# A change to a kernel

A Trainium2 kernel in raw Bass. Each change is traced through the code before it is run; then its result is given, and at the end why.

## The inputs

From the reference program:

~~~python
D_MODEL = 1024
BATCH = 1
SEQ = 256
DEPTH = 2
CHUNK = 64
HEAD_DIM = 64
SSM_WIDTH = D_MODEL // 4
ATT_WIDTH = (D_MODEL - SSM_WIDTH) // 2
RET_WIDTH = D_MODEL - SSM_WIDTH - ATT_WIDTH
ATT_HEADS = ATT_WIDTH // HEAD_DIM
RET_HEADS = RET_WIDTH // HEAD_DIM
IN_COLS = 3 * ATT_WIDTH + 4 * RET_WIDTH + SSM_WIDTH
ATT_LEFT_CHUNKS = 8
ATT_BAND = (ATT_LEFT_CHUNKS + 1) * CHUNK
REL_CLIP = 256
ROPE_BASE = 10000.0
SSM_GROUP = 16
SSM_GROUPS = SSM_WIDTH // SSM_GROUP
SSM_STATE = 64
PEER_HEADS = 8
PEER_TOPK = 16
PEER_NKEYS = 128
PEER_QDIM = 256
PEER_N = PEER_NKEYS * PEER_NKEYS
PEER_BLOCK = 128
EPS = 1e-6
kernel_name = 'hybrid_streaming_encoder_block'
~~~

## The kernel

This version passes the check below. Parts that the changes do not touch are left out, as marked.

~~~python
import math
from contextlib import ExitStack
import numpy as np
import concourse.bass as bass
from concourse import mybir
F32 = mybir.dt.float32
F32R = mybir.dt.float32r
U32 = mybir.dt.uint32
BF16 = mybir.dt.bfloat16
ALU = mybir.AluOpType
ACT = mybir.ActivationFunctionType
AX = mybir.AxisListType
P = 128
L = 2
D = 1024
T = 256
KT = D // P
TT = T // P
CHUNK = 64
HD = 64
NH = 6
AW = NH * HD
# ... lines 23 to 31 left out
NE = NK
EPS = 1e-6
NEG = -1e30
MT_FIRST, MT_LAST = (0, 1, 2, 6, 7), (3, 4, 5)
MT_AT = dict(zip(MT_FIRST + MT_LAST, (0, 256, 512, 768, 1024, 1536, 1792, 2048)))
# ... lines 37 to 39 left out
TWO_PI_HI = 6.28125
TWO_PI_LO = 2.0 * math.pi - 6.28125
# ... lines 42 to 47 stand in the diff
NM = NE - AHEAD
AHEAD_TILE = 82
# ... lines 50 to 55 left out
C_BADA, C_NMIX, C_NFFN, C_GAIN, C_D, C_LRE, C_LIM, C_LDT = 0, 48, 56, 64, 72, 74, 82, 90
C_ALL = 98
SH1, SC1, G1, SH2, SC2, G2 = range(6)
def trunk(nc, xT, c, cols, fcol, w_ada, w_in, w_out, w_q, w_glu, rel_bias, b_re, b_im, c_re, c_im,
          subkeys, u_tab, v_tab, ident_c, iota_c, decay_c, rope_c, perm_c, mask_c, outT):
    ctx = ExitStack()
    with ctx:
        base = 16512
        def at(name, floats, shape, dt=F32):
            return nc.alloc_sbuf_tensor_at(name, shape, dt, offset=base + 4 * floats)
        def sem(name):
            return ctx.enter_context(nc.semaphore(name))
        WT = at("gates_T", 0, [P, NE, T])
        HT = at("h_T", 0, [P, KT, T])
# ... lines 70 to 84 left out
        DEC0 = at("decay_0", 14848, [P, NH, T])
        DEC1 = at("decay_1", 16384, [P, NH, P])
# ... lines 87 to 92 left out
        MT = at("merged_T", 21504, [P, KT, T])
# ... lines 94 to 115 left out
        X = at("x_T", 32768, [P, KT, T])
# ... lines 117 to 142 left out
        RING = at("weight_ring", 34816, [P, 4, D])
        CBN = at("next_cond", 4096, [P, D])
        RAWU = [at(f"u_ahead_{a}", 2560 if a == 10 else 19200 + 1024 * a, [P, KT, P]) for a in range(A_TOP)]
        GEA = at("gelu_ahead", 29440, [P, A_TOP, T])
        H32 = at("h_fp32", 45056, [P, KT, T])
        RAWG = (at("u_ahead_even", 43008, [P, KT, P]), RING[:, 3, :].rearrange("p (k n) -> p k n", n=P))
        GEG = at("gelu_ahead_late", 44032, [P, 4, T])
        GER = at("gelu_back", 5120, [P, AHEAD, T])
        GHA = at("gated_ahead_hi", 10240, [P, AHEAD, T], F32R)
        GLA = at("gated_ahead_lo", 15360, [P, AHEAD, T], F32R)
# ... lines 153 to 159 stand in the diff
        WQL = at("w_q_lo", 40960, [P, 2, KT, P], F32R)
        OHA = at("onehot_gate", 38912, [P, 4, 4, P])
# ... lines 162 to 170 left out
        COLS = at("cols", 52480, [P, L, C_ALL])
        FCOL = at("final_gain", 52680, [P, KT])
        MODS = [at("mod", 52688, [P, 6, KT]), at("next_mod", 53072, [P, 6, KT])]
        AMP = at("amp", 52736, [P, KT])
        MASK = at("masks", 52944, [P, 10])
        SM = at("softmax_stat", 52752, [P, 4, 12])
# ... lines 177 to 185 left out
        PS = ctx.enter_context(nc.psum_tensor("ps", [P, 8, 512], F32))
        ps = PS[:, :, :].rearrange("p b n -> p (b n)")
        in_x = sem("x_loaded")
        in_cols = sem("cols_loaded")
        in_small = sem("gain_and_masks_loaded")
# ... lines 191 to 197 stand in the diff
        in_ring = [sem(f"ring_loaded_{i}") for i in range(4)]
        out_done = sem("out_done")
# ... lines 200 to 210 left out
        rstd_mm = sem("rstd_spread")
        std_done = sem("std_done")
# ... lines 213 to 222 stand in the diff
        rot_mm = sem("rot_product")
        rot_done = sem("rotated_done")
# ... lines 225 to 243 left out
        cf_done = sem("cf_done")
        sy_mm = sem("ssm_y_product")
        sy_in = sem("ssm_y_sum")
        sy_gelu = sem("ssm_gelu_done")
        glu_mm = sem("glu_product")
# ... lines 249 to 255 stand in the diff
        ks_mm = sem("key_scores_product")
        ks_ev = sem("key_scores_taken")
# ... lines 258 to 286 left out
        g_hi = sem("gated_hi_done")
        g_ready = sem("gated_split")
# ... lines 289 to 295 stand in the diff
        kept_rest = sem("last_gelu_ahead_stored")
        kept_late = [sem(f"late_gelu_ahead_stored_{a}") for a in range(4)]
# ... lines 298 to 308 left out
        NSTREAM = IN_TILES + KT + 16
        assert NSTREAM % 4 == 3
        def ring_pos(l, n):
            full, slot = (NSTREAM + 1) // 4 + NM // 2, n % 4
            return slot, 16 * (l * full - (l if slot == 3 else 0) + n // 4 + 1)
        def expert_pos(l, v, b):
            full, slot = (NSTREAM + 1) // 4 + NM // 2, 2 * v + b
# ... lines 316 to 325 stand in the diff
            for l in range(L):
# ... lines 327 to 330 left out
                def stream(n):
                    slot, value = ring_pos(l, n)
                    if n >= 4:
                        m = n - 4
                        if m < TILE_OUT:
                            g, a = divmod(m - 14, 3)
                            if m < 14:
                                sp.wait_ge(proj_mm, l * N_PROJ + m + 1)
                            elif a < 2:
                                sp.wait_ge(wide_mm, l * 6 + 2 * g + a + 1)
                            else:
                                sp.wait_ge(proj_mm, l * N_PROJ + 16 + 2 * g)
                        elif m < TILE_Q:
                            sp.wait_ge(wo_mm, l * KT + m - TILE_OUT + 1)
# ... lines 345 to 352 left out
                    sp.dma_start(RING[:, slot, :], src).then_inc(in_ring[slot], 16)
                if l == 0:
                    sp.dma_start(COLS[:, :, :], cols).then_inc(in_cols, 16)
                    sp.dma_start(IOTA[:, :], iota_c).then_inc(in_iota, 16)
                    sp.dma_start(CB[:, :], bass.AP(c.tensor, 0, [[0, P], [1, D]])).then_inc(in_c, 16)
                    for m in range(4):
                        ada(m)
                    sp.dma_start(X[:, :, :], xT.rearrange("(k p) t -> p k t", p=P)).then_inc(in_x, 16)
# ... lines 361 to 365 left out
                def ahead_late(i):
                    sp.dma_start(RAWG[i % 2][:, :, :], u_tab[l, NM + A_TOP + i].rearrange("p (k n) -> p k n", n=P)).then_inc(
# ... lines 368 to 372 left out
                sp.dma_start(CRAW[:, 0, :, :], c_re[l]).then_inc(in_ssm, 16)
# ... lines 374 to 381 stand in the diff
                m = 16
                for n in range(4, NSTREAM):
                    if n == TILE_Q:
# ... lines 385 to 397 stand in the diff
                        slot, _ = expert_pos(l, v, e)
                        last = NSTREAM - 1 - (NSTREAM - 1 - slot) % 4
                        if slot == 3:
                            break
                        sp.wait_ge(wq_split, l * 16 + last - TILE_Q + 1)
                        sp.dma_start(RING[:, slot, :], (v_tab if v else u_tab)[l, e]).then_inc(in_ring[slot], 16)
# ... lines 404 to 407 left out
                sp.wait_ge(ahead_gelu, l * AHEAD + A_TOP)
                sp.dma_start(KEPT[l, :, 8:A_TOP, :], GEA[:, 8:A_TOP, :]).then_inc(kept_rest, 16)
                for i in range(A_GATE):
                    sp.wait_ge(ahead_mm, l * AHEAD + A_TOP + i + 1)
                    if i + 2 < A_GATE:
                        ahead_late(i + 2)
                    elif i % 2:
                        sp.dma_start(RING[:, 3, :], v_tab[l, 1]).then_inc(in_ring[3], 16)
                    sp.wait_ge(ahead_gelu, l * AHEAD + A_TOP + i + 1)
                    sp.dma_start(KEPT[l, :, A_TOP + i, :], GEG[:, i % 4, :]).then_inc(kept_late[i % 4], 16)
                def expert_tile(e, b):
                    sp.wait_ge(u_split, e + (l * NM + 1))
                    sp.dma_start(RING[:, b, :], u_tab[l, e + 2]).then_inc(in_ring[b], 16)
                    sp.wait_ge(v_split, e + (l * NE + 1))
                    sp.dma_start(RING[:, 2 + b, :], v_tab[l, e + 2]).then_inc(in_ring[2 + b], 16)
# ... lines 423 to 431 left out
                def back(e):
                    a = e - FETCH_TILE
                    if a == 0:
                        sp.wait_ge(g_prod, l * NM + FETCH_TILE)
# ... lines 436 to 441 left out
                if l == 0:
                    sp.wait_ge(g_prod, 20)
                    sp.dma_start(CBN[:, :], bass.AP(c.tensor, 0, [[0, P], [1, D]])).then_inc(in_c, 16)
# ... lines 445 to 458 left out
                sp.wait_ge(g_prod, l * NM + 101)
                for a in range(AHEAD):
                    if a == 4:
                        sp.wait_ge(g_prod, (l + 1) * NM)
                        sp.dma_start(IOTA[:, :], iota_c).then_inc(in_iota, 16)
                        sp.dma_start(IDENT[:, :], ident_c).then_inc(in_const, 16)
                    if a >= TAIL_RING:
                        sp.wait_ge(v_split, l * NE + NM + a - TAIL_RING + 1)
                    sp.dma_start(RAWV[a % TAIL_RING][:, :], v_tab[l, NM + a]).then_inc(in_tail[a % TAIL_RING], 16)
                sp.wait_ge(v_used, (l + 1) * NE)
            for half in range(2):
                k = half * KT // 2
                sp.wait_ge(normed, 2 * L * KT + k + KT // 2)
                sp.dma_start(outT.rearrange("(k p) t -> p k t", p=P)[:, k:k + KT // 2, :],
                             HT[:, k:k + KT // 2, :]).then_inc(out_done, 16)
            sp.wait_ge(out_done, 32)
        @block.tensor
        def _(pe):
            mm = nc.tensor.matmul
            def sum_squares(n, ks=range(KT)):
                pe.wait_ge(ones_ready, n // 2 + 1)
                bank = 4 * (n % 2)
# ... lines 481 to 491 left out
            for l in range(L):
# ... lines 493 to 495 left out
                def tile(n):
                    slot, value = ring_pos(l, n)
                    if n not in loaded:
# ... lines 499 to 513 stand in the diff
                        g, a = divmod(n - 14, 3)
                        w = tile(n)
                        if a == 0:
                            pe.wait_ge(proj_ev, l * N_PROJ + 13 + 2 * g)
                        for t in range(TT):
# ... lines 519 to 521 left out
                            if a == 2:
                                last.then_inc(proj_mm, 1)
                        if a < 2:
                            last.then_inc(wide_mm, 1)
                def ssm_input(u):
                    if u:
                        pe.wait_ge(bu_ev, 2 * l + 1)
                        pe.wait_ge(proj_ev, l * N_PROJ + 2)
                    else:
                        pe.wait_ge(bt_done, l + 1)
                        pe.wait_ge(proj_ev, l * N_PROJ + 1)
# ... lines 533 to 538 left out
                def ssm_output(u):
                    if u == 0:
                        pe.wait_ge(cf_done, l + 1)
# ... lines 542 to 559 left out
                pe.wait_ge(proj_ev, l * N_PROJ + 8)
# ... lines 561 to 573 left out
                pe.wait_ge(proj_ev, l * N_PROJ + 14)
# ... lines 575 to 602 left out
                pe.wait_ge(proj_ev, l * N_PROJ + 18)
# ... lines 604 to 618 left out
                for part, ks in enumerate((MT_FIRST, MT_LAST)):
                    pe.wait_ge(merged, 2 * l + part + 1)
                    for k in ks:
                        for t in range(TT):
# ... lines 623 to 634 stand in the diff
                pe.wait_ge(in_sub, 16 * (l + 1))
                def key_scores(n):
# ... lines 637 to 640 left out
                    for t in range(TT):
                        last = mm(PS[:, 6 + n % 2, t * P:(t + 1) * P], QT[:, n % 2, t * P:(t + 1) * P],
# ... lines 643 to 649 stand in the diff
                        pe.wait_ge(ahead_gelu, l * AHEAD + a - 1)
                    for k in range(KT):
                        last = mm(PS[:, 2 + a % 2, 0:T], RAWU[a][:, k, :], H32[:, k, :], start=(k == 0), stop=(k == KT - 1))
# ... lines 653 to 699 left out
                def ahead_step(i, k):
                    if k == 0:
                        pe.wait_ge(in_late[i % 2], 16 * (len(range(i % 2, A_GATE, 2)) * l + i // 2 + 1))
                        pe.wait_ge(ahead_gelu, l * AHEAD + A_TOP + i - 1)
# ... lines 704 to 738 left out
                def add_ahead(a):
                    if a == 0:
                        pe.wait_ge(ahead_split, (l + 1) * AHEAD)
                    pe.wait_ge(v_split, l * NE + NM + a + 1)
# ... lines 743 to 773 left out
        def _(pool):
            nc.gpsimd.memset(ZERO4[:, :], 0.0).then_inc(zeros_ready, 1)
            pool.wait_ge(zeros_ready, 1)
            gp = nc.gpsimd
            steps = [0]
            def step(ins):
                steps[0] += 1
# ... lines 781 to 786 stand in the diff
                    for half in range(2):
# ... lines 788 to 793 stand in the diff
                gp.memset(CFIM[:, :, :], 0.0)
                gp.tensor_tensor(CTMP[:, 0, :, :], CRAW[:, 0, :, :], bc(13), ALU.mult)
                gp.tensor_tensor(CTMP[:, 1, :, :], CRAW[:, 1, :, :], bc(14), ALU.mult)
                gp.tensor_tensor(CTMP[:, 2, :, :], CRAW[:, 0, :, :], bc(14), ALU.mult)
                step(gp.tensor_tensor(CTMP[:, 3, :, :], CRAW[:, 1, :, :], bc(13), ALU.mult))
                gp.tensor_tensor(CTMP[:, 0, :, :], CTMP[:, 0, :, :], CTMP[:, 1, :, :], ALU.subtract)
                step(gp.tensor_tensor(CTMP[:, 2, :, :], CTMP[:, 2, :, :], CTMP[:, 3, :, :], ALU.add))
                for n, (cf, sign) in enumerate(((CFRE, 1.0), (CFIM, -1.0))):
                    for g in range(2):
# ... lines 803 to 808 stand in the diff
                    gp.tensor_tensor(WQL[:, n % 2, :, :], RING[:, slot, :].rearrange("p (k n) -> p k n", n=P),
                                     WQH[:, n % 2, :, :].bitcast(F32), ALU.subtract).then_inc(wq_split, 1)
                def copy_keys(b, tok):
                    nc.gpsimd.tensor_tensor(KEY4[:, b, 0:4], SELT[:, 1, bass.ds(tok, 4)], ZERO4[:, :], ALU.add).then_inc(key_copied, 1)
# ... lines 813 to 849 left out
        def _(act):
            fn = nc.scalar.activation
            def w_q_high(l, n):
                slot, value = ring_pos(l, TILE_Q + n)
                act.wait_ge(in_ring[slot], value)
                fn(WQH[:, n % 2, :, :], RING[:, slot, :].rearrange("p (k n) -> p k n", n=P), ACT.Copy).then_inc(wq_hi, 1)
            def norm(n):
                for k in range(KT):
# ... lines 858 to 861 left out
                    fn(SQ[:, k, :], X[:, k, :], ACT.Square).then_inc(squared, 1)
                act.wait_ge(var_done, n + 1)
                fn(RS[:, :], RS[:, :], ACT.Sqrt).then_inc(std_done, 1)
                if n % 2:
                    w_q_high(n // 2, 1)
            def shift(n, which):
                for k in range(KT):
                    act.wait_ge(normed, n * KT + k + 1)
                    fn(HT[:, k, :], HT[:, k, :], ACT.Identity, bias=MODS[n // 2][:, which, k:k + 1]).then_inc(h_done, 1)
            for l in range(L):
                def ssm_exp(l, n):
# ... lines 873 to 875 left out
                    else:
                        fn(SV[:, 0, :], COLS[:, l, C_LDT:C_LDT + ST], ACT.Exp).then_inc(ssm_x, 1)
                def ssm_sine(l):
                    act.wait_ge(ssm_a, 3 * l + 1)
                    fn(SV[:, 6, :], SV[:, 5, :], ACT.Sin)
                    fn(SV[:, 7, :], SV[:, 5, :], ACT.Sin, scale=0.5).then_inc(ssm_s, 1)
                def trig(l, u, step):
                    cos, sin = TRIG[l][u]
                    if step == 0:
                        act.wait_ge(ssm_a, 3 * l + 2 + u)
                        fn(cos[:, :, :], sin[:, :, :], ACT.Sin, scale=0.5).then_inc(act_step, 1)
                    elif step == 1:
                        act.wait_ge(act_step, 4 * l + 2 * u + 1)
                        fn(sin[:, :, :], sin[:, :, :], ACT.Sin)
                    elif step == 2:
                        fn(cos[:, :, :], cos[:, :, :], ACT.Square).then_inc(act_step, 1)
                    else:
                        act.wait_ge(act_step, 4 * l + 2 * u + 2)
                        fn(cos[:, :, :], cos[:, :, :], ACT.Copy, scale=-2.0, bias=1.0).then_inc(ssm_s, 1)
                if l == 0:
# ... lines 896 to 900 left out
                    fn(CB[:, :], CB[:, :], ACT.Silu).then_inc(cond_done, 1)
# ... lines 902 to 907 stand in the diff
                         + [(QA[:, :, a, :], None) for a in range(3)] + [(KA[:, a, :], 1.0) for a in range(3)]
                         + [(o[:, t, :], 1.0) for o in (VA, VR, GR) for t in range(TT)])
                def taken(j):
                    o, scale = place[j]
                    act.wait_ge(proj_mm, l * N_PROJ + j + 1)
                    if scale is None:
                        for parity in range(2):
                            last = fn(o[:, parity, :], PS[:, 5 + j % 3, 0:T], ACT.Copy, scale=MASK[:, 6 + parity:7 + parity])
# ... lines 916 to 928 stand in the diff
                act.wait_ge(glu_mm, l + 1)
                fn(ZG[:, :, :], PS[:, 3:5, SW:2 * SW], ACT.Sigmoid).then_inc(glu_gate, 1)
                for j in range(14, 16):
                    taken(j)
                act.wait_ge(att_sub, l + 1)
                fn(SAB[:, :], SAB[:, :], ACT.Exp).then_inc(att_exp, 1)
                taken(16)
# ... lines 936 to 954 stand in the diff
                    act.wait_ge(normed, (2 * l + 1) * KT + k + 1)
                    fn(HH[:, k, :], HT[:, k, :], ACT.Identity, bias=MODS[l][:, SH2, k:k + 1]).then_inc(h_hi, 1)
                for k in range(KT):
                    last = fn(H32[:, k, :], HT[:, k, :], ACT.Identity, bias=MODS[l][:, SH2, k:k + 1])
# ... lines 959 to 962 left out
                for n in range(16):
# ... lines 964 to 966 left out
                    fn(QT[:, n % 2, :], PS[:, 4 + n % 2, 0:T], ACT.Copy).then_inc(q_ev, 1)
# ... lines 968 to 978 left out
                fn(SELT[:, :, :].rearrange("p a (t k) -> p a t k", t=TT), PS[:, 0:TT, 0:3 * P].rearrange("p t (a k) -> p a t k", a=3),
                   ACT.Copy).then_inc(pickt, 1)
# ... lines 981 to 985 left out
                def gates(c, i, tok):
                    act.wait_ge(w_mm, l * 64 + i * 8 + c + 1)
                    fn(WT[:, :, tok:tok + 4], PS[:, c % 4, :].rearrange("p (t i) -> p i t", t=4), ACT.Copy).then_inc(w_ev, 1)
                def gelu_late(i):
                    act.wait_ge(ahead_mm, l * AHEAD + A_TOP + i + 1)
# ... lines 991 to 1006 left out
                def u_high(e, b, i):
                    slot, n = expert_pos(l, 0, b)
                    act.wait_ge(in_ring[slot], i * 16 + n * 16)
                    return fn(UH[:, b, :, :], RING[:, slot, :].rearrange("p (k n) -> p k n", n=P), ACT.Copy).then_inc(u_hi, 1)
                def v_high(e, b, i):
                    slot, n = expert_pos(l, 1, b)
                    act.wait_ge(in_ring[slot], i * 16 + n * 16)
                    return fn(VH[:, b, :], RING[:, slot, :], ACT.Copy).then_inc(v_hi, 1)
                def gelu(e, b):
                    act.wait_ge(s_mm, e + 1)
                    fn(GE[:, b, :], PS[:, 4 + b, T:2 * T], ACT.Copy).then_inc(s_low, 1)
# ... lines 1018 to 1069 left out
        def _(dve):
# ... lines 1071 to 1076 left out
            def rms(n):
                dve.wait_ge(sumsq, n + 1)
                bank = 4 * (n % 2)
# ... lines 1080 to 1109 left out
            def top16(rows, taken=None):
# ... lines 1111 to 1115 left out
                for half in range(2):
# ... lines 1117 to 1124 left out
                    if half == 0:
                        for r, (src, rest, vals, _) in enumerate(rows):
                            dve.wait_ge(*wrote[r])
                            ins = v.match_replace(rest, vals[:, o], src, -3.0e38)
                            if taken and r == len(rows) - 1:
                                ins.then_inc(taken[0], 1)
# ... lines 1131 to 1135 left out
            for l in range(L):
                def ssm_angle(l):
                    dve.wait_ge(ssm_x, 2 * l + 1)
                    v.tensor_tensor(SV[:, 1, :], COLS[:, l, C_LRE:C_LRE + ST], SV[:, 0, :], ALU.mult).then_inc(ssm_e, 1)
# ... lines 1140 to 1178 left out
                def ada(i):
                    for j in range(8):
                        dve.wait_ge(in_ada[j], (i + 1) * 16)
                        v.tensor_tensor_reduce(out=ADA[:, j, :], in0=ADA[:, j, :], in1=CB[:, :], scale=1.0, scalar=0.0,
                                               op0=ALU.mult, op1=ALU.add, accum_out=ADA8[:, j:j + 1]).then_inc(ada_used, 1)
                    dve.wait_ge(ada_used, (i + 1) * 8)
                    v.tensor_tensor(MODS[0][:, i, :], ADA8[:, :], COLS[:, 0, i * 8:i * 8 + 8], ALU.add).then_inc(mod_done, 1)
# ... lines 1186 to 1195 left out
                else:
                    rms(2 * l)
# ... lines 1198 to 1203 stand in the diff
                        ssm_factors(0, part)
                    for step in range(6):
                        angles(0, 1, step)
                for u in range(2):
# ... lines 1208 to 1219 left out
                    v.tensor_tensor(ZIM[:, :, :], TA[:, :, :], TB[:, :, :], ALU.subtract).then_inc(bu_ev, 1)
                    dve.wait_ge(bu_ev, 2 * l + u + 1)
                    for r in range(4):
                        mag = SV[:, 2, 4 * u + r:4 * u + r + 1].to_broadcast([P, T])
                        v.tensor_tensor_scan(ZRE[:, r, :], mag, ZRE[:, r, :], 0.0, ALU.mult, ALU.add)
                        last = v.tensor_tensor_scan(ZIM[:, r, :], mag, ZIM[:, r, :], 0.0, ALU.mult, ALU.add)
# ... lines 1226 to 1228 left out
                    v.tensor_tensor(COS[:, :, :], COS[:, :, :], ZIM[:, :, :], ALU.mult)
                    link(v.tensor_tensor(SIN[:, :, :], SIN[:, :, :], ZRE[:, :, :], ALU.mult))
# ... lines 1231 to 1237 stand in the diff
                link(v.tensor_tensor(QK[:, :, :], QK[:, :, :], ROPE[:, 0, :].unsqueeze(1).to_broadcast([P, 6, T]), ALU.mult))
                dve.wait_ge(sy_mm, 2 * l + 2)
                for u in range(2):
                    last = v.scalar_tensor_tensor(YG[:, u, :], UT[:, u, :], COLS[:, l, C_D + u:C_D + u + 1],
                                                  PS[:, 4, u * T:(u + 1) * T], ALU.mult, ALU.add)
# ... lines 1243 to 1251 left out
                for t in range(TT):
                    link(v.tensor_tensor_reduce(out=SCR[:, 0:SW], in0=ZG[:, t, :], in1=ZG[:, t, :],
                                                scale=1.0, scalar=0.0, op0=ALU.mult, op1=ALU.add,
# ... lines 1255 to 1264 left out
                v.reduce_max(SM[:, 0, 0:NH], SA[:, :, :], AX.X).then_inc(att_in, 1)
                link(v.reduce_max(SM[:, 0, NH:12], SB[:, :, :], AX.X))
                v.tensor_tensor(SA[:, :, :], SA[:, :, :], SM[:, 0, 0:NH].unsqueeze(2).to_broadcast([P, NH, P]), ALU.subtract)
# ... lines 1268 to 1273 stand in the diff
                dve.wait_ge(att_exp, l + 1)
                v.reduce_sum(SM[:, 1, 0:NH], SA[:, :, :], AX.X)
                link(v.reduce_sum(SM[:, 1, NH:12], SB[:, :, :], AX.X))
                link(v.reciprocal(SM[:, 1, :], SM[:, 1, :]))
                if l == 0:
                    ada(3)
                yr = YR[:, :, :].rearrange("p t (h e) -> p (t h) e", e=HD)
                dve.wait_ge(ry_mm, l + 1)
                link(v.tensor_copy(YR[:, :, :], PS[:, 0:2, 0:AW]))
                link(v.reduce_sum(SM[:, 2, :], yr, AX.X))
                link(v.tensor_scalar(SM[:, 2, :], SM[:, 2, :], -1.0 / HD, None, ALU.mult))
# ... lines 1285 to 1291 stand in the diff
                                           PS[:, 2 + t, 0:AW].rearrange("p (h e) -> p h e", e=HD),
                                           SM[:, 1, t * NH:(t + 1) * NH].unsqueeze(2).to_broadcast([P, NH, HD]), ALU.mult)
                link(last)
                for t in range(TT):
                    link(v.tensor_tensor_reduce(out=SCR[:, 0:AW], in0=MERGED[:, t, 0:AW], in1=MERGED[:, t, 0:AW],
                                                scale=1.0, scalar=0.0, op0=ALU.mult, op1=ALU.add,
# ... lines 1298 to 1306 stand in the diff
                    last = v.tensor_scalar(MERGED[:, t, 0:AW], MERGED[:, t, 0:AW], RMS[:, t:t + 1], None, ALU.mult)
                last.then_inc(merged, 1)
# ... lines 1309 to 1321 stand in the diff
                def h_low(k):
                    dve.wait_ge(h_hi, l * KT + k + 1)
                    v.scalar_tensor_tensor(HL[:, k, :], HT[:, k, :], MODS[l][:, SH2, k:k + 1], HH[:, k, :].bitcast(F32), ALU.add,
                                           ALU.subtract).then_inc(h_split, 1)
# ... lines 1326 to 1406 left out
                def u_low(e, b):
                    dve.wait_ge(u_hi, e + 1)
                    v.tensor_tensor(UL[:, b, :, :], RING[:, b, :].rearrange("p (k n) -> p k n", n=P),
                                    UH[:, b, :, :].bitcast(F32), ALU.subtract).then_inc(u_split, 1)
                def v_low(e, b):
                    dve.wait_ge(v_hi, e + (l * AHEAD + 1))
                    v.tensor_tensor(VL[:, b, :], RING[:, 2 + b, :], VH[:, b, :].bitcast(F32), ALU.subtract).then_inc(v_split, 1)
# ... lines 1414 to 1502 left out
def _tables():
# ... lines 1504 to 1519 left out
    return dict(ident_c=np.eye(P, dtype=np.float32), iota_c=f(np.broadcast_to(np.arange(T), (P, T))),
                decay_c=f(np.concatenate([dec0, dec1], axis=1)), rope_c=f(rope), perm_c=perm, mask_c=f(mask))
def _layout(i):
# ... lines 1523 to 1529 left out
    return dict(
# ... lines 1531 to 1535 left out
        u_tab=i["peer_u"].reshape(L, NE, P, KT, P).transpose(0, 1, 4, 3, 2).reshape(L, NE, P, D),
# ... lines 1537 to 1554 left out
~~~

## The check

Each version is built for the chip and then run in the instruction-level simulator with its race detector on. The run must end, and the outputs must be finite and agree with the reference within bounds. A version can fail by a data race, a semaphore race, a deadlock, NaN or inf, wrong values, a read of memory that it has not written, or a refusal by the build. The simulator fills memory that was never written with NaN and refuses most reads of bytes that still belong to an earlier tile. The race detector takes semaphore waits and drains, with what follows from them, as order. Queue order serves between TensorE's matmuls and transposes, except in the row-tile case below; on another engine it does not order a compute instruction's write after an earlier compute instruction's read, whatever the distance. It also counts as data races, when nothing orders them, two engines on one PSUM bank and 32-partition quadrant, reads included; two matmuls from different row tiles of one tiling mode into one bank and quadrant; and two Pool instructions in which different Q7 cores both read or both write the same 16 partitions, the cores being counted from each operand's start partition. A wait on an engine's compute instruction covers its earlier compute instructions. Most reads of SBUF or PSUM bytes last written under another tensor's name are refused, padding included.

## Change 1, to the kernel above

~~~diff
--- before.py
+++ after.py
@@ -42,6 +42,7 @@
 ROUND = 1.5 * 2.0 ** 23
 PI = 3.1415925
 A_TOP = 11
+A_RING = 11
 A_GATE = 9
 AHEAD = A_TOP + A_GATE
 TAIL_RING = 9
@@ -153,7 +154,14 @@
         V_AT = (0, 1024, 2048, 3072, 4096, 20480, 21504, 22528, 23552)
         RAWV = [at(f"v_tail_{a}", o, [P, D]) for a, o in enumerate(V_AT)]
         KEPT = nc.dram_tensor("gelu_kept", (L, P, AHEAD, T), F32, kind="Internal").ap()
-        SCR = at("scratch_row", 43008, [P, D])
+        SCR = at("scratch_row", 42496, [P, AW])
+        RINGL = at("weight_ring_lo", 34816, [P, 4, D], F32R)
+        MHH = at("mix_h_hi", 7936, [P, KT, T], F32R)
+        MHL = at("mix_h_lo", 14848, [P, KT, T], F32R)
+        WIH = at("w_in_hi", 11776, [P, 3, KT, P], F32R)
+        WOH = at("w_out_hi", 43008, [P, 4, KT, P], F32R)
+        MTH = at("merged_T_hi", 21504, [P, KT, T], F32R)
+        MTL = at("merged_T_lo", 0, [P, KT, T], F32R)
         ANGLE = [at("angles", 44032, [P, 4, T]), at("next_angles", 28672, [P, 4, T])]
         TURNS = [at("turns", 10240, [P, 4, T]), at("next_turns", 29696, [P, 4, T])]
         WQH = at("w_q_hi", 38912, [P, 2, KT, P], F32R)
@@ -191,7 +199,12 @@
         in_iota = sem("iota_loaded")
         in_c = sem("c_loaded")
         in_const = sem("const_loaded")
-        in_mix = sem("mix_tables_loaded")
+        in_mix = sem("rope_and_bias_loaded")
+        in_dec = sem("decays_loaded")
+        mh_hi = sem("mix_h_hi_done")
+        mh_split = sem("mix_h_split")
+        w_hi = sem("weight_hi_done")
+        w_split = sem("weight_split")
         in_sub = sem("subkeys_loaded")
         in_perm = sem("perm_loaded")
         in_ada = [sem(f"ada_loaded_{i}") for i in range(8)]
@@ -213,10 +226,8 @@
         normed = sem("normed")
         h_done = sem("h_done")
         h_hi = sem("h_hi_done")
-        rvar = sem("ret_var_done")
-        rstd_done = sem("ret_std_done")
-        mvar = sem("merge_var_done")
-        mstd = sem("merge_std_done")
+        mvar = sem("head_and_merge_var_done")
+        mstd = sem("head_and_merge_std_done")
         h_split = sem("h_split_done")
         proj_mm = sem("proj_product")
         proj_ev = sem("proj_evacuated")
@@ -249,7 +260,8 @@
         glu_gate = sem("glu_gate_done")
         merged = sem("merged_done")
         mt_mm = sem("merged_transposed")
-        mt_ev = sem("merged_T_taken")
+        mt_hi = sem("merged_T_hi_done")
+        mt_split = sem("merged_T_split")
         wo_mm = sem("w_out_product")
         q_mm = sem("query_product")
         q_ev = sem("query_taken")
@@ -289,7 +301,7 @@
         v_used = sem("experts_summed")
         s_low = sem("expert_scores_low_half_taken")
         s_sum = sem("expert_scores_summed")
-        in_ahead = [sem(f"u_ahead_loaded_{a}") for a in range(A_TOP)]
+        in_ahead = [sem(f"u_ahead_pair_loaded_{a}") for a in range((A_RING + 1) // 2)]
         in_late = [sem(f"u_ahead_late_loaded_{i}") for i in range(2)]
         in_tail = [sem(f"v_tail_loaded_{a}") for a in range(TAIL_RING)]
         kept_most = sem("first_gelu_ahead_stored")
@@ -316,10 +328,20 @@
             n = (NSTREAM + 1) // 4 - (1 if slot == 3 else 0)
             return slot, l * full - (l if slot == 3 else 0) + n + 1
         LATE_STORES = [len(range(i, A_GATE, 4)) for i in range(4)]
+        def ahead_loaded(l, a):
+            pair = a % A_RING // 2
+            tiles = [b // A_RING for b in range(A_TOP) if b % A_RING // 2 == pair]
+            return in_ahead[pair], 16 * (l * len(tiles) + sum(b <= a // A_RING for b in tiles))
         TILE_IN, TILE_OUT, TILE_Q = 0, IN_TILES, IN_TILES + KT
         IN_ORDER = [21, 22, 9, 10, 11, 12, 13, 14, 0, 1, 2, 3, 4, 5, 6, 7, 8, 15, 16, 17, 18, 19, 20]
         ADA_BEHIND = [16 + min(8, 2 * max(0, n - 3)) for n in range(15)] + [26, 28, 30, 32, 32, 32, 32, 32, 32, 40]
         N_PROJ = 20
+        SPLIT_FROM = (4, 2)
+        N_SPLIT = [14 - j + KT for j in SPLIT_FROM]
+        def split_at(l, j):
+            return sum(N_SPLIT[:l]) + (j - SPLIT_FROM[l] if j < 14 else j - TILE_OUT + 14 - SPLIT_FROM[l]) + 1
+        MT_ORDER = MT_FIRST + MT_LAST
+        W_OUT_AT = [5, 0, 1, 2, 3, 4, 6, 7]
         block = ctx.enter_context(nc.Block())
         @block.sync
         def _(sp):
@@ -374,8 +396,6 @@
                 sp.dma_start(CRAW[:, 1, :, :], c_im[l]).then_inc(in_ssm, 16)
                 sp.dma_start(WGLU[:, :, :], w_glu[l].rearrange("(k p) n -> p k n", p=P)).then_inc(in_ssm, 16)
                 sp.dma_start(ROPE[:, :, :], rope_c).then_inc(in_mix, 16)
-                sp.dma_start(DEC0[:, :, :], decay_c[:, 0:NH * T].rearrange("p (h t) -> p h t", h=NH)).then_inc(in_mix, 16)
-                sp.dma_start(DEC1[:, :, :], decay_c[:, NH * T:].rearrange("p (h t) -> p h t", h=NH)).then_inc(in_mix, 16)
                 sp.dma_start(BIAS[:, :, :], bass.AP(rel_bias.tensor, l * NH * 513 + 129,
                                                     [[1, P], [513, NH], [1, T]])).then_inc(in_mix, 16)
                 sp.dma_start(MT[:, 0, 0:P], perm_c).then_inc(in_perm, 16)
@@ -385,13 +405,16 @@
                         sp.wait_ge(merged, 2 * l + 2)
                         sp.dma_start(SUBT[:, :, :], subkeys[l].rearrange("p (n k) -> p n k", k=NK)).then_inc(in_sub, 16)
                     stream(n)
+                    if n == 17:
+                        sp.dma_start(DEC0[:, :, :], decay_c[:, 0:NH * T].rearrange("p (h t) -> p h t", h=NH)).then_inc(in_dec, 16)
+                        sp.dma_start(DEC1[:, :, :], decay_c[:, NH * T:].rearrange("p (h t) -> p h t", h=NH)).then_inc(in_dec, 16)
                     while l == 0 and m < ADA_BEHIND[min(n, len(ADA_BEHIND) - 1)]:
                         ada(m)
                         m += 1
                     if n == TILE_Q + 3:
                         sp.wait_ge(ada_used, N_ADA)
                         for a in range(A_TOP):
-                            sp.dma_start(RAWU[a][:, :, :], u_tab[l, NM + a].rearrange("p (k n) -> p k n", n=P)).then_inc(in_ahead[a], 16)
+                            sp.dma_start(RAWU[a][:, :, :], u_tab[l, NM + a].rearrange("p (k n) -> p k n", n=P)).then_inc(in_ahead[a // 2], 16)
                         ahead_late(0)
                 for v in (0, 1):
                     for e in (0, 1):
@@ -499,15 +522,30 @@
                         pe.wait_ge(in_ring[slot], value)
                         loaded.add(n)
                     return RING[:, slot, :].rearrange("p (k n) -> p k n", n=P)
+                def three_passes(out, hi, n, xh, xl, ks=range(KT), waits=None):
+                    lo = RINGL[:, ring_pos(l, n)[0], :].rearrange("p (k n) -> p k n", n=P)
+                    for i, k in enumerate(ks):
+                        if waits:
+                            pe.wait_ge(waits, l * KT + i + 1)
+                        mm(out, hi[:, k, :], xh[:, k, :], start=(i == 0), stop=False)
+                        mm(out, hi[:, k, :], xl[:, k, :], start=False, stop=False)
+                        last = mm(out, lo[:, k, :], xh[:, k, :], start=False, stop=(i == KT - 1))
+                    return last
                 def project(j):
                     bank = 5 + j % 3
                     if j >= 3:
                         pe.wait_ge(proj_ev, l * N_PROJ + j - 2)
-                    w = tile(j)
-                    for k in range(KT):
-                        if j == 0:
-                            pe.wait_ge(h_done, l * KT + k + 1)
-                        last = mm(PS[:, bank, 0:T], w[:, k, :], HT[:, k, :], start=(k == 0), stop=(k == KT - 1))
+                    if j < SPLIT_FROM[l]:
+                        w = tile(j)
+                        for k in range(KT):
+                            if j == 0:
+                                pe.wait_ge(h_done, l * KT + k + 1)
+                            last = mm(PS[:, bank, 0:T], w[:, k, :], HT[:, k, :], start=(k == 0), stop=(k == KT - 1))
+                    else:
+                        pe.wait_ge(w_split, split_at(l, j))
+                        if j == SPLIT_FROM[l]:
+                            pe.wait_ge(mh_split, (l + 1) * KT)
+                        last = three_passes(PS[:, bank, 0:T], WIH[:, j % 3, :, :], j, MHH, MHL)
                     last.then_inc(proj_mm, 1)
                 def project_wide(tiles):
                     for n in tiles:
@@ -623,12 +661,11 @@
                             o = MT_AT[k] + t * P
                             last = nc.tensor.transpose(ps[:, o:o + P], MERGED[:, t, k * P:(k + 1) * P], IDENT[:, :])
                     last.then_inc(mt_mm, 1)
-                pe.wait_ge(mt_ev, 2 * l + 2)
                 for d in range(KT):
-                    w = tile(TILE_OUT + d)
-                    for k in range(KT):
-                        last = mm(ps[:, d * T:(d + 1) * T], w[:, k, :], MT[:, k, :], start=(k == 0), stop=(k == KT - 1))
-                    last.then_inc(wo_mm, 1)
+                    pe.wait_ge(w_split, split_at(l, TILE_OUT + d))
+                    o = W_OUT_AT[d] * T
+                    three_passes(ps[:, o:o + T], WOH[:, d % 4, :, :], TILE_OUT + d, MTH, MTL, MT_ORDER,
+                                 mt_split if d == 0 else None).then_inc(wo_mm, 1)
                     if d == KT - 2:
                         sum_squares(2 * l + 1, range(4))
                 sum_squares(2 * l + 1, range(4, KT))
@@ -643,7 +680,7 @@
                                   SUBT[:, n, :], start=True, stop=True)
                     last.then_inc(ks_mm, 1)
                 def ahead(a):
-                    pe.wait_ge(in_ahead[a], 16 * (l + 1))
+                    pe.wait_ge(*ahead_loaded(l, a))
                     if a == 0:
                         pe.wait_ge(h32_done, l + 1)
                     if a >= 2:
@@ -781,6 +818,13 @@
                 ins.then_inc(pool_step, 1)
                 pool.wait_ge(pool_step, steps[0])
             for l in range(L):
+                def weight_low(j):
+                    slot, _ = ring_pos(l, j)
+                    hi = WIH[:, j % 3, :, :] if j < 14 else WOH[:, (j - TILE_OUT) % 4, :, :]
+                    pool.wait_ge(w_hi, split_at(l, j))
+                    gp.tensor_tensor(RINGL[:, slot, :].rearrange("p (k n) -> p k n", n=P),
+                                     RING[:, slot, :].rearrange("p (k n) -> p k n", n=P), hi.bitcast(F32),
+                                     ALU.subtract).then_inc(w_split, 1)
                 pool.wait_ge(in_small, 32)
                 pool.wait_ge(in_ssm, 80 * (l + 1))
                 for n, bt in enumerate((BTRE, BTIM)):
@@ -788,6 +832,9 @@
                         last = gp.tensor_scalar(bt[:, :, half * STATES:(half + 1) * STATES], BRAW[:, n, :, :],
                                                MASK[:, half:half + 1], None, ALU.mult)
                 last.then_inc(bt_done, 1)
+                if l:
+                    weight_low(2)
+                    weight_low(3)
                 pool.wait_ge(f_done, l + 1)
                 bc = lambda n: SV[:, n, :].unsqueeze(2).to_broadcast([P, ST, GCH])
                 gp.memset(CFRE[:, :, :], 0.0)
@@ -803,6 +850,11 @@
                         rows = slice(g * STATES, (g + 1) * STATES)
                         last = gp.tensor_scalar(cf[rows, :, GCH * g:GCH * (g + 1)], CTMP[rows, 2 * n, :, :], sign, None, ALU.mult)
                 last.then_inc(cf_done, 1)
+                pool.wait_ge(cf_done, l + 1)
+                for j in range(4, 14):
+                    weight_low(j)
+                for d in range(KT):
+                    weight_low(TILE_OUT + d)
                 for n in range(16):
                     slot, _ = ring_pos(l, TILE_Q + n)
                     pool.wait_ge(wq_hi, l * 16 + n + 1)
@@ -902,6 +954,10 @@
                     for step in range(4):
                         trig(0, 0, step)
                     act.wait_ge(in_small, 32)
+                else:
+                    slot, value = ring_pos(l, 2)
+                    act.wait_ge(in_ring[slot], value)
+                    fn(WIH[:, 2, :, :], RING[:, slot, :].rearrange("p (k n) -> p k n", n=P), ACT.Copy).then_inc(w_hi, 1)
                 norm(2 * l)
                 shift(2 * l, SH1)
                 place = ([(UT[:, a, :], 1.0) for a in range(2)] + [(QK[:, a, :], 1.0) for a in range(6)]
@@ -916,13 +972,36 @@
                         last.then_inc(proj_ev, 1)
                     else:
                         fn(o, PS[:, 5 + j % 3, 0:o.shape[-1]], ACT.Copy).then_inc(proj_ev, 1)
-                for j in range(5):
+                def mix_high(k):
+                    fn(MHH[:, k, :], HT[:, k, :], ACT.Copy).then_inc(mh_hi, 1)
+                def weight_high(j):
+                    slot, value = ring_pos(l, j)
+                    act.wait_ge(in_ring[slot], value)
+                    if j < 14:
+                        hi = WIH[:, j % 3, :, :]
+                        if j - 3 >= SPLIT_FROM[l]:
+                            act.wait_ge(proj_mm, l * N_PROJ + j - 2)
+                    else:
+                        hi = WOH[:, (j - TILE_OUT) % 4, :, :]
+                        if j - TILE_OUT >= 4:
+                            act.wait_ge(wo_mm, l * KT + j - TILE_OUT - 3)
+                    fn(hi, RING[:, slot, :].rearrange("p (k n) -> p k n", n=P), ACT.Copy).then_inc(w_hi, 1)
+                act.wait_ge(h_done, (l + 1) * KT)
+                for k in range(KT):
+                    if k == 4:
+                        taken(0)
+                    mix_high(k)
+                taken(1)
+                if l:
+                    weight_high(3)
+                weight_high(4)
+                for j in range(2, 13):
                     taken(j)
-                if l == 0:
-                    for step in range(4):
-                        trig(0, 1, step)
-                for j in range(5, 13):
-                    taken(j)
+                    if 5 <= j + 3 < 14:
+                        weight_high(j + 3)
+                    if l == 0 and j == 4:
+                        for step in range(4):
+                            trig(0, 1, step)
                 act.wait_ge(sy_in, l + 1)
                 fn(YG[:, :, :], YG[:, :, :], ACT.Gelu_apprx_tanh).then_inc(sy_gelu, 1)
                 taken(13)
@@ -936,19 +1015,22 @@
                 taken(17)
                 act.wait_ge(pt_mm, l + 1)
                 fn(PT[:, :, :], ps[:, 0:18 * P].rearrange("p (n k) -> p n k", k=P), ACT.Copy).then_inc(pt_ev, 1)
-                act.wait_ge(rvar, l + 1)
-                fn(SM[:, 3, :], SM[:, 3, :], ACT.Sqrt).then_inc(rstd_done, 1)
-                act.wait_ge(mvar, l + 1)
+                act.wait_ge(mvar, 2 * l + 1)
+                fn(SM[:, 3, :], SM[:, 3, :], ACT.Sqrt).then_inc(mstd, 1)
+                act.wait_ge(mvar, 2 * l + 2)
                 fn(RMS[:, :], RMS[:, :], ACT.Sqrt).then_inc(mstd, 1)
                 for j in range(18, N_PROJ):
                     act.wait_ge(proj_mm, l * N_PROJ + j + 1)
                     fn(GR[:, j - 18, :], PS[:, 5 + j % 3, 0:AW], ACT.Silu).then_inc(proj_ev, 1)
+                for d in range(2):
+                    weight_high(TILE_OUT + d)
                 for part, ks in enumerate((MT_FIRST, MT_LAST)):
                     act.wait_ge(mt_mm, 2 * l + part + 1)
                     for k in ks:
-                        last = fn(MT[:, k, :], ps[:, MT_AT[k]:MT_AT[k] + T], ACT.Copy,
-                                  scale=COLS[:, l, C_GAIN + k:C_GAIN + k + 1])
-                    last.then_inc(mt_ev, 1)
+                        fn(MTH[:, k, :], ps[:, MT_AT[k]:MT_AT[k] + T], ACT.Copy,
+                           scale=COLS[:, l, C_GAIN + k:C_GAIN + k + 1]).then_inc(mt_hi, 1)
+                for d in range(2, KT):
+                    weight_high(TILE_OUT + d)
                 w_q_high(l, 0)
                 norm(2 * l + 1)
                 for k in range(KT):
@@ -1198,6 +1280,9 @@
                 link(v.scalar_tensor_tensor(AMP[:, :], MODS[l][:, SC1, :], 1.0, COLS[:, l, C_NMIX:C_NMIX + KT],
                                             ALU.add, ALU.mult))
                 norm(2 * l, AMP)
+                for k in range(KT):
+                    dve.wait_ge(mh_hi, l * KT + k + 1)
+                    v.tensor_tensor(MHL[:, k, :], HT[:, k, :], MHH[:, k, :].bitcast(F32), ALU.subtract).then_inc(mh_split, 1)
                 if l == 0:
                     v.tensor_copy(IDENTB[:, :], IDENT[:, :]).then_inc(ident_ready, 1)
                     for part in range(3):
@@ -1231,7 +1316,7 @@
                     v.tensor_tensor(ZRE[:, :, :], TA[:, :, :], TB[:, :, :], ALU.subtract)
                     v.tensor_tensor(ZIM[:, :, :], COS[:, :, :], SIN[:, :, :], ALU.add).then_inc(xs_done, 1)
                     dve.wait_ge(xs_done, 2 * l + u + 1)
-                dve.wait_ge(in_mix, 64 * (l + 1))
+                dve.wait_ge(in_mix, 32 * (l + 1))
                 dve.wait_ge(rot_mm, l + 1)
                 v.tensor_tensor(ROT[:, :, :], ps[:, 0:1536].rearrange("p (a t) -> p a t", t=T),
                                 ROPE[:, 1, :].unsqueeze(1).to_broadcast([P, 6, T]), ALU.mult).then_inc(rot_read, 1)
@@ -1268,6 +1353,7 @@
                 v.tensor_tensor(SB[:, :, :], SB[:, :, :], SM[:, 0, NH:12].unsqueeze(2).to_broadcast([P, NH, T]),
                                 ALU.subtract).then_inc(att_sub, 1)
                 dve.wait_ge(ret_mm, l + 1)
+                dve.wait_ge(in_dec, 32 * (l + 1))
                 v.tensor_tensor(SR0[:, :, :], ps[:, 0:1536].rearrange("p (h t) -> p h t", h=NH), DEC0[:, :, :], ALU.mult)
                 v.tensor_tensor(SR1[:, :, :], ps[:, 1536:2304].rearrange("p (h t) -> p h t", h=NH), DEC1[:, :, :],
                                 ALU.mult).then_inc(ret_in, 1)
@@ -1285,7 +1371,7 @@
                 link(v.tensor_tensor(yr, yr, SM[:, 2, :].unsqueeze(2).to_broadcast([P, 12, HD]), ALU.add))
                 link(v.tensor_tensor(YSQ, yr, yr, ALU.mult))
                 link(v.reduce_sum(SM[:, 3, :], YSQ, AX.X))
-                v.tensor_scalar(SM[:, 3, :], SM[:, 3, :], 1.0 / HD, EPS, ALU.mult, ALU.add).then_inc(rvar, 1)
+                v.tensor_scalar(SM[:, 3, :], SM[:, 3, :], 1.0 / HD, EPS, ALU.mult, ALU.add).then_inc(mvar, 1)
                 dve.wait_ge(ao_mm, l + 1)
                 for t in range(TT):
                     last = v.tensor_tensor(MERGED[:, t, 0:AW].rearrange("p (h e) -> p h e", e=HD),
@@ -1298,9 +1384,9 @@
                                                 accum_out=RMS[:, t:t + 1]))
                 v.tensor_scalar(RMS[:, 2:4], RMS[:, 2:4], 1.0 / SW, EPS, ALU.mult, ALU.add)
                 v.tensor_scalar(RMS[:, 0:2], RMS[:, 0:2], 1.0 / AW, EPS, ALU.mult, ALU.add).then_inc(mvar, 1)
-                dve.wait_ge(rstd_done, l + 1)
+                dve.wait_ge(mstd, 2 * l + 1)
                 link(v.reciprocal(SM[:, 3, :], SM[:, 3, :]))
-                dve.wait_ge(mstd, l + 1)
+                dve.wait_ge(mstd, 2 * l + 2)
                 link(v.reciprocal(RMS[:, :], RMS[:, :]))
                 for t in range(TT):
                     v.tensor_scalar(MERGED[:, t, 2 * AW:D], ZG[:, t, :], RMS[:, 2 + t:3 + t], None, ALU.mult)
@@ -1309,13 +1395,17 @@
                 link(v.tensor_tensor(yr, yr, SM[:, 3, :].unsqueeze(2).to_broadcast([P, 12, HD]), ALU.mult))
                 dve.wait_ge(proj_ev, (l + 1) * N_PROJ)
                 v.tensor_tensor(MERGED[:, :, AW:2 * AW], YR[:, :, :], GR[:, :, :], ALU.mult).then_inc(merged, 1)
+                for i, k in enumerate(MT_ORDER):
+                    dve.wait_ge(mt_hi, l * KT + i + 1)
+                    v.scalar_tensor_tensor(MTL[:, k, :], ps[:, MT_AT[k]:MT_AT[k] + T], COLS[:, l, C_GAIN + k:C_GAIN + k + 1],
+                                           MTH[:, k, :].bitcast(F32), ALU.mult, ALU.subtract).then_inc(mt_split, 1)
                 if l == 0:
                     ada(4)
                 link(v.scalar_tensor_tensor(AMP[:, :], MODS[l][:, SC2, :], 1.0, COLS[:, l, C_NFFN:C_NFFN + KT],
                                             ALU.add, ALU.mult))
                 for d in range(KT):
                     dve.wait_ge(wo_mm, l * KT + d // 2 * 2 + 2)
-                    v.scalar_tensor_tensor(X[:, d, :], ps[:, d * T:(d + 1) * T], MODS[l][:, G1, d:d + 1], X[:, d, :],
+                    v.scalar_tensor_tensor(X[:, d, :], ps[:, W_OUT_AT[d] * T:(W_OUT_AT[d] + 1) * T], MODS[l][:, G1, d:d + 1], X[:, d, :],
                                            ALU.mult, ALU.add).then_inc(x_ready, 1)
                 dve.wait_ge(x_ready, (2 * l + 1) * KT)
                 rms(2 * l + 1)
~~~

### Trace

1. Hunks in order.
- `A_RING = 11`.
- `SCR` shrinks to floats 42496–42880. New float32r tensors: `RINGL` over `RING`, `MHH` 7936–9984, `MHL` 14848–16896, `WIH` 11776–14848, `WOH` 43008–47104, `MTH` over `MT`, `MTL` over `HT`.
- New semaphores `in_dec`, `mh_hi`, `mh_split`, `w_hi`, `w_split`.
- `rvar` and `rstd_done` merge into `mvar` and `mstd`.
- `mt_ev` becomes `mt_hi` and `mt_split`.
- `in_ahead` goes from 11 to 6 semaphores.
- Helpers `ahead_loaded`, `split_at`, `MT_ORDER`, `W_OUT_AT`.
- SP: `DEC0`/`DEC1` loads move behind `stream(17)`; `RAWU` loads use `in_ahead[a // 2]`.
- PE: `three_passes` for projections from `SPLIT_FROM[l]` and for w_out; the `mt_ev` wait goes; `ahead` waits per pair.
- Pool: `weight_low` writes `RINGL`.
- ACT: `mix_high`, `weight_high`, merged `mvar` waits, `MTH` copies out of PSUM.
- DVE: `MHL`, `in_mix` at 32, `in_dec`, merged `mstd` waits, `MTL` out of PSUM, the `X` update at `W_OUT_AT`.

2. Counts of `w_hi` and `w_split`. `IN_ORDER` has 23 entries, so `TILE_OUT` = 23 and `NSTREAM` = 47, which meets the assert. `N_SPLIT` = [18, 20]. Layer 0: j = 4 gives 1, j = 13 gives 10, tile 23 gives 11, tile 30 gives 18. Layer 1: j = 2 gives 19, j = 13 gives 30, tile 30 gives 38. ACT increments in layer 1 for tiles 2, 3, 4, 5 to 13, 23 to 30, and Pool goes in the same order. The counts agree.

3. `in_ahead`. Pair 0 has `tiles` = [0, 0], so a = 0 and a = 1 both wait for 32 in layer 0 and 64 in layer 1. Pair 5 holds tile 10 alone: 16, then 32. Each wait is the full total of its DMAs. `in_mix` keeps two DMAs per layer against `32 * (l + 1)`, and `in_dec` has two against the same value. The new semaphores number one fewer than the removed ones.

4. `mvar` and `mstd`. DVE raises `mvar` for `SM[:, 3, :]` first and `RMS` second; ACT waits for 2l+1, then 2l+2. `mstd` mirrors this. Each semaphore has one incrementing engine.

5. `RINGL` over `RING`. Can Pool overwrite a slot that ACT still reads? `pool.wait_ge(w_hi, split_at(l, j))` follows ACT's copy, which itself follows `in_ring`. PE reads `RINGL` after `w_split`, under the name Pool wrote. The next DMA into the slot waits on `proj_mm` or `wo_mm`, which follow `w_split`. All operands are SBUF and start at partition 0. `WIH` slot reuse: tile 7 rewrites slot 1 after `proj_mm` 5, the end of projection 4; in layer 1 tile 5 rewrites slot 2 after `proj_mm` 23. `WOH` tile 27 waits for `wo_mm` 1. Each reuse has its line.

6. Other aliases. `MHL` covers `DEC0` and part of `DEC1`. `stream(17)` has m = 13 and waits for `proj_mm` 14, the last reader of `MHL`, before the decay loads are issued. The early `WIH[:, 2]` write in layer 1 (13824–14848) lies over `GHA`; it follows tile 2's DMA, which SP issues after `sp.wait_ge(v_used, (l + 1) * NE)`. `MTL` overwrites `HT` after `mt_hi`, and DVE has already waited for `proj_ev` 20, past the last wide projection. The tensors of lines 70 to 142 that may lie under `MHH`, `WIH` and `WOH` are left out.

7. A cycle of waits? Layer 0: `MHL` needs `mh_hi` 8, which needs `taken(0)`; projection 0 is unsplit. Projection 4 needs `w_split` 1, so `f_done` and `cf_done`; DVE reaches `ssm_factors` right after the `MHL` loop. For w_out, tiles 23 to 26 wait on `proj_mm` and `wide_mm` only, and tile 27 waits for `wo_mm` 1, which needs `w_split` 11 and `mt_split` 8, all issued before ACT's `weight_high(27)` blocks. The printed lines form no cycle; PE's call order in lines 542 to 618 is left out.

8. The transposed merge in PSUM. A bank holds 512 floats. `MT_AT` gives k0 at 0 and k1 at 256 (bank 0), k2 at 512 and k6 at 768 (bank 1), k7 at 1024 (bank 2), k3 at 1536 and k4 at 1792 (bank 3), k5 at 2048 (bank 4). Before the change only ACT read these. Now ACT runs `fn(MTH[:, k, :], ps[:, MT_AT[k]:MT_AT[k] + T], ...).then_inc(mt_hi, 1)` and DVE runs `dve.wait_ge(mt_hi, l * KT + i + 1)` before reading `ps[:, MT_AT[k]:MT_AT[k] + T]`.
- i = 0: DVE waits for `mt_hi` 1 and reads k0 in bank 0. ACT's next copy, k1, is also in bank 0 and raises `mt_hi` to 2.
- i = 2: DVE waits for 3 and reads bank 1; ACT's fourth copy, k6, is in bank 1.
- i = 5: DVE waits for 6 and reads bank 3; ACT's seventh copy, k4, is in bank 3.
- i = 7: DVE waits for 8 and is alone in bank 4.

Does anything order DVE's k0 read against ACT's k1 read? DVE's previous wait on ACT is `proj_ev` 20, raised before any `MTH` copy. ACT's waits there are `in_ring`, and `mt_mm` 1, which follows `merged` 1, earlier than DVE's loop. ACT never waits on `mt_split` in these lines. The Trainium skill, "PSUM — Partial Sum Buffer", states that two engines on one bank and quadrant collide, a ScalarE read against a VectorE read included, even at disjoint columns. Both read all 128 partitions, so they share bank and quadrants, and by these waits the pair is unordered on every schedule.

9. w_out tile d = 0. `W_OUT_AT[0]` = 5 gives columns 1280–1536, free bytes but in bank 2 beside k7. The first matmul waits only for `mt_split` 1 and `w_split` 11. ACT's read of k7 (fifth copy) and DVE's read at i = 4 are covered by neither: `w_hi` 11 comes before the `MTH` loop. PE writes bank 2 while two engines may read it, a second conflict. The removed `pe.wait_ge(mt_ev, 2 * l + 2)` was what kept PE out.

10. The `X` update. The wait `wo_mm, l * KT + d // 2 * 2 + 2` paired tiles that shared a bank. Now d = 1 sits at 0 and d = 2 at 256, both in bank 0. DVE reads d = 1 after `wo_mm` 2, while PE starts d = 2 on `w_split` 13 alone. The same holds for d = 3 (512) against d = 4 (768) in bank 1. A third conflict of the same kind.

11. Operands. The `MTL` instruction takes one tensor input from PSUM, its scalar and second input from SBUF. Each `three_passes` output is 256 columns inside one bank, with `start` on its first matmul only, and the groups run one after another, so no open sum loses its bits. `stop` falls on i = 7.

12. Weighing. Counts, aliases and wait chains close on the printed lines up to the merge of layer 0. The first fault expected is step 8, ACT on k1 against DVE on k0 in bank 0, certain as a matter of ordering. Steps 9 and 10 follow closely and are of the same class. The forecast is a data race by PSUM bank conflict.

Verdict before the run: it fails with a data race (chance of passing: 3 in 100).

### Result

The version failed with a data race.

~~~text
PsumBankConflict: PSUM bank conflict (core 0): DVE READ(ps) and the earlier Activation READ(ps) both use PSUM bank 0, partitions 0-31, and nothing orders them: the earlier instruction is Activation instruction #81 and engine DVE is only synchronized with Activation instructions through #80.
Prior Instruction I-7022 : ACT Activation out=[dt.float32r@merged_T_hi_159_set+256:[[2048, 128], [1, 256]]] in=[dt.float32@ps_set+256:[[4096, 128], [1, 256]], 0, dt.float32@cols_177_set+65:[[196, 128], [1, 1]], 0] func=ActivationFunctionType.Copy  update:S[merged_T_hi_done]++1
Current Instruction I-8860 : DVE TensorScalarPtr wait:S[merged_T_hi_done]>=1 out=[dt.float32r@merged_T_lo_160_set:[[2048, 128], [1, 256]]] in=[dt.float32@ps_set:[[4096, 128], [1, 256]], dt.float32@cols_177_set+64:[[196, 128], [1, 1]], dt.float32@merged_T_hi_159_set:[[2048, 128], [1, 256]]] op0=AluOpType.mult reverse0=False op1=AluOpType.subtract reverse1=False apply_transpose=False is_tensor_scalar_addr=False is_scalar_tensor_tensor=True is_tensor_tensor_scan=False negate_second_output=False  update:S[merged_T_split]++1
~~~

## Trying a fix

Step 8 found it: the I-8860 wait for `mt_hi` 1 orders Activation only through #80, leaving I-7022 (#81) free on bank 0. DVE must wait for each bank's last `MTH` copy. Steps 9 and 10 need a free bank for tile 0 and paired tiles sharing banks.

~~~diff
--- before.py
+++ after.py
@@ -342,5 +342,5 @@
             return sum(N_SPLIT[:l]) + (j - SPLIT_FROM[l] if j < 14 else j - TILE_OUT + 14 - SPLIT_FROM[l]) + 1
         MT_ORDER = MT_FIRST + MT_LAST
-        W_OUT_AT = [5, 0, 1, 2, 3, 4, 6, 7]
+        W_OUT_AT = [14, 15, 2, 3, 4, 5, 6, 7]
         block = ctx.enter_context(nc.Block())
         @block.sync
@@ -1397,5 +1397,5 @@
                 v.tensor_tensor(MERGED[:, :, AW:2 * AW], YR[:, :, :], GR[:, :, :], ALU.mult).then_inc(merged, 1)
                 for i, k in enumerate(MT_ORDER):
-                    dve.wait_ge(mt_hi, l * KT + i + 1)
+                    dve.wait_ge(mt_hi, l * KT + (2, 2, 4, 4, 5, 7, 7, 8)[i])
                     v.scalar_tensor_tensor(MTL[:, k, :], ps[:, MT_AT[k]:MT_AT[k] + T], COLS[:, l, C_GAIN + k:C_GAIN + k + 1],
                                            MTH[:, k, :].bitcast(F32), ALU.mult, ALU.subtract).then_inc(mt_split, 1)
~~~

DVE now enters a bank only after ACT's last copy from it, and ACT waits for nothing from that loop. Tiles 0 and 1 use bank 7, evacuated before `mt_split` 1; later pairs share banks 1 to 3, matching the `X` waits. Tile 0 still consumes the splits one by one. The risk is an overlap with left-out tensors, or a later fault in layer 1, which the first run never reached; a pass is more likely than not. Chance of passing: 77 in 100.

The patched version passed the check.

The run confirms that the race is gone in the simulator and that nothing behind it fails the check; the patched version was not run on a chip. It cures the fault. It gives up the overlap of DVE and ACT inside a bank. "ACT waits for nothing from that loop" holds through the copies and `weight_high` of tile 26: tile 27 waits for `wo_mm` 1, behind `mt_split` 8. That bank 7 is free rested partly on left-out lines.

## Why change 1 failed

The rule comes from the Trainium skill, "PSUM — Partial Sum Buffer": two engines on one bank and quadrant collide, read against read and disjoint columns included. Before the change ACT alone read the transposes in these banks, and PE waited on `mt_ev`. A chip is harmed when the reads overlap: status 1004, mostly wrong read data (not run for this kernel).

The trace in hindsight. Step 8 decided it. Step 2 inferred `TILE_OUT` = 23 from the length of `IN_ORDER`, since `IN_TILES` is left out. Steps 6 and 7 rested on left-out tensors and PE's call order; the failing run stopped before settling them, but the patched version keeps those `MHH`, `WIH`, `WOH` placements and projection waits, which settles them for the simulator. Step 10 left out one pair: d = 0 at 1280 and d = 5 at 1024 share bank 2, and DVE reads d = 0 after `wo_mm` 2 with no order against PE's d = 5. The conflicts of steps 9 and 10 were not run alone; the patched version has none of them.

To carry over. When a change brings a second engine to a PSUM bank, as reader or writer, or moves matmul outputs, map each column offset to its bank and check that waits, in either direction, order the two engines' accesses to the same bank and quadrant, not only those to the same columns.
